# A change to a kernel

A Trainium2 kernel in Tile. Each change is traced through the code before it is run; then its result is given, and at the end why.

## The inputs

From the reference program:

~~~python
D_MODEL = 1024
BATCH = 1
SEQ = 1024
DEPTH = 1
POOL_WINDOWS = (2, 4, 8, 16)
POOL_GROUPS = len(POOL_WINDOWS)
POOL_WIDTH = D_MODEL // 2
POOL_GROUP_DIM = POOL_WIDTH // POOL_GROUPS
HEAD_DIM = 64
N_Q_HEADS = D_MODEL // 128
N_KV_HEADS = 2
Q_PER_KV = N_Q_HEADS // N_KV_HEADS
ATTN_WIDTH = N_Q_HEADS * HEAD_DIM
KV_WIDTH = N_KV_HEADS * HEAD_DIM
WINDOW = 128
BLOCK = WINDOW
ROPE_THETA = 10000.0
N_BRANCHES = 2
IN_COLS = POOL_WIDTH + ATTN_WIDTH + 2 * KV_WIDTH + N_BRANCHES * D_MODEL
SPLITS = (POOL_WIDTH, POOL_WIDTH + ATTN_WIDTH, POOL_WIDTH + ATTN_WIDTH + KV_WIDTH,
          POOL_WIDTH + ATTN_WIDTH + 2 * KV_WIDTH)
N_GROUPS = 4
EXPERTS_PER_GROUP = 8
N_EXPERTS = N_GROUPS * EXPERTS_PER_GROUP
TOP_K = 2
D_EXPERT = D_MODEL // 2
MOE_BLOCK = 128
ALPHA = (2 * DEPTH) ** 0.25
BETA = (8 * DEPTH) ** -0.25
LN_EPS = 1e-5
kernel_name = "hybrid_pool_bandattn_hiermoe_encoder"
_drawn_inputs = setup_inputs
def setup_inputs(seed: int = 0) -> dict:
    key = jax.random.key(seed)
    ks = jax.random.split(key, 24)
    n = jax.random.normal
    f32 = jnp.float32
    C = POOL_GROUP_DIM
    return {
        "x": n(ks[0], (BATCH, SEQ, D_MODEL), f32),
        "w_in": n(ks[1], (DEPTH, D_MODEL, IN_COLS), f32) * D_MODEL ** -0.5,
        "b_in": 0.02 * n(ks[2], (DEPTH, IN_COLS), f32),
        "w_pool_mix": n(ks[3], (DEPTH, POOL_GROUPS, C, C), f32) * C ** -0.5,
        "b_pool_mix": 0.02 * n(ks[4], (DEPTH, POOL_GROUPS, C), f32),
        "pool_scale": 1.0 + 0.1 * n(ks[5], (DEPTH, POOL_WIDTH), f32),
        "attn_sink": 0.5 * n(ks[6], (DEPTH, N_Q_HEADS), f32),
        "w_pool_br": n(ks[7], (DEPTH, POOL_WIDTH, D_MODEL), f32) * POOL_WIDTH ** -0.5,
        "w_attn_br": n(ks[8], (DEPTH, ATTN_WIDTH, D_MODEL), f32) * ATTN_WIDTH ** -0.5,
        "w_o": n(ks[9], (DEPTH, D_MODEL, D_MODEL), f32) * D_MODEL ** -0.5 * BETA,
        "ln1_g": 1.0 + 0.02 * n(ks[10], (DEPTH, D_MODEL), f32),
        "ln1_b": 0.02 * n(ks[11], (DEPTH, D_MODEL), f32),
        "w_router_group": n(ks[12], (DEPTH, D_MODEL, N_GROUPS), f32) * D_MODEL ** -0.5,
        "b_router_group": 0.01 * n(ks[13], (DEPTH, N_GROUPS), f32),
        "w_router_expert": n(ks[14], (DEPTH, D_MODEL, N_EXPERTS), f32) * D_MODEL ** -0.5,
        "b_router_expert": 0.01 * n(ks[15], (DEPTH, N_EXPERTS), f32),
        "w_gate": n(ks[16], (DEPTH, N_EXPERTS, D_MODEL, D_EXPERT), f32) * D_MODEL ** -0.5,
        "w_up": n(ks[17], (DEPTH, N_EXPERTS, D_MODEL, D_EXPERT), f32) * D_MODEL ** -0.5,
        "w_down": n(ks[18], (DEPTH, N_EXPERTS, D_EXPERT, D_MODEL), f32) * D_EXPERT ** -0.5 * BETA,
        "ln2_g": 1.0 + 0.02 * n(ks[19], (DEPTH, D_MODEL), f32),
        "ln2_b": 0.02 * n(ks[20], (DEPTH, D_MODEL), f32),
    }
def setup_inputs(seed=0):
    import zlib
    import numpy as np
    out = dict(_drawn_inputs(seed))
    spreads = {}
    factors = {'b_in': 5.678,
     'b_pool_mix': 5.576,
     'attn_sink': 29.696,
     'b_router_group': 28.661,
     'b_router_expert': 23.646,
     'ln2_g': 8.05,
     'ln2_b': 8.368}
    for name, (base, spread) in spreads.items():
        noise = np.random.default_rng([zlib.crc32(name.encode()), seed]).standard_normal(out[name].shape)
        drawn = base * np.exp(spread * noise) if base else spread * noise
        out[name] = __import__('jax').numpy.asarray(drawn.astype(out[name].dtype))
    for name, factor in factors.items():
        out[name] = (out[name] * factor).astype(out[name].dtype)
    return out
~~~

## The kernel

This version passes the check below. Parts that the changes do not touch are left out, as marked.

~~~python
import math
from contextlib import ExitStack
import numpy as np
import concourse.bass as bass
import concourse.tile as tile
from concourse import mybir
from concourse.bass import ds
from concourse._compat import with_exitstack
F32 = mybir.dt.float32
F32R = mybir.dt.float32r
BF = mybir.dt.bfloat16
I32 = mybir.dt.int32
# ... lines 13 to 15 left out
PSUM = bass.MemoryType.PSUM
DRAM = bass.MemoryType.DRAM
S = 1024
D = 1024
NT = S // 128
KT = D // 128
HD = 64
# ... lines 23 to 26 left out
NE = 32
DE = 512
ALPHA = 2.0 ** 0.25
EPS = 1e-5
OVF_MAX = 40
FIXED = 4
NV = NE - FIXED
CAP_UNIT = 8
CAPS = [128] * 5 + [112, 104, 104, 96, 96, 88, 80, 80] + [72] * 4 + [64] * 10 + [32]
# ... lines 36 to 47 left out
):
# ... lines 49 to 53 left out
    w_pool_br, w_attn_br, w_o, ln1_g, ln1_b, ln2_g, ln2_b = (
# ... lines 55 to 57 left out
    act, dve, pe, pool, sp = nc.scalar, nc.vector, nc.tensor, nc.gpsimd, nc.sync
    const = ctx.enter_context(tc.tile_pool(name="const", bufs=1))
    big = ctx.enter_context(tc.tile_pool(name="big", bufs=NBIG))
    dram = ctx.enter_context(tc.tile_pool(name="dram", bufs=1, space=DRAM))
    ctx.enter_context(tc.manual_schedule())
    def bigtile(shape, dt, name):
        return big.tile(shape, dt, name=name, tag="b")
    def bcast(ap, n, parts=128):
        return bass.AP(tensor=ap.tensor, offset=ap.offset, ap=[[0, parts], [1, n]])
    x1d = dram.tile([S + 128, D], F32, name="x1d")
    accd = dram.tile([S + 128, D], F32, name="accd")
    tabd = dram.tile([RANKS * NE, 2], I32, name="tabd")
    ident = const.tile([128, 128], F32, name="ident")
# ... lines 71 to 79 left out
        pe.matmul(ps, lh, rh, start=first, stop=False)
        pe.matmul(ps, lh, rl, start=False, stop=False)
        pe.matmul(ps, ll, rh, start=False, stop=last)
    HALF = [slice(0, 512), slice(512, 1024)]
# ... lines 84 to 88 left out
    attc = pa.enter_context(tc.tile_pool(name="attc", bufs=1, reuse_waits="tile"))
    attp = pa.enter_context(tc.tile_pool(name="attw", bufs=1, reuse_waits="tile"))
    pap = pa.enter_context(tc.tile_pool(name="pap", bufs=1, space=PSUM, reuse_waits="tile"))
# ... lines 92 to 117 left out
    XP = {}
    def x_turn(i, kk):
        tag, bufs = (("s", 2), (f"pT{i % 2}", 1))[kk]
        XP[i, kk] = pap.tile([128, 4, 128], F32, name="xT", tag=tag, bufs=bufs)
# ... lines 122 to 124 left out
    def x_split(i, kk):
        sl = slice(i * 128, (i + 1) * 128)
# ... lines 127 to 132 left out
        for kk in range(2):
# ... lines 134 to 146 left out
        ps = pap.tile([128, 256], F32, name="kvp", tag="mt"[i % 2])
# ... lines 148 to 167 left out
        ps = pap.tile([128, 2, NKV, 128], F32, name="kTp", tag="o")
# ... lines 169 to 173 left out
    def wkv_split(q, eng=dve):
        sl = slice(2 * q, 2 * q + 2)
# ... lines 176 to 178 left out
    for kk in range(2):
# ... lines 180 to 213 left out
        ps = pap.tile([128, 4, 128], F32, name="qTp", tag="t")
# ... lines 215 to 218 left out
    SC, PR, ST, PT, OP, RS = {}, {}, {}, {}, {}, {}
    def krange(b):
        return max(b - 1, 0), min(b + 1, NT - 1)
    def score(n):
# ... lines 223 to 226 left out
        ps = pap.tile([128, 384], F32, name="sc", tag="s", bufs=2)
# ... lines 228 to 235 left out
            ST[b] = attp.tile([128, 4, NH], F32, name="st", bufs=3)
        st = ST[b]
# ... lines 238 to 241 left out
    def exps(n):
# ... lines 243 to 245 left out
        ps, st = SC[n], ST[b]
        p = attp.tile([128, 384], F32, name="p", bufs=2)
        act.activation(p[:, :nk * 128], ps[:, :nk * 128], AF.Exp, bias=st[:, 1, h:h + 1],
                       scale=HD ** -0.5, accum_out=st[:, 2, h:h + 1])
# ... lines 250 to 254 left out
        for kt in range(k1 - k0 + 1):
# ... lines 256 to 275 left out
    def pv(b, kv, kt):
# ... lines 277 to 281 left out
        st = vS[:, k0 + kt, kv].rearrange("p a d -> p (a d)")
# ... lines 283 to 290 left out
    def norm_a(b):
        st = ST[b]
        dve.tensor_add(st[:, 3, :], sinkb, st[:, 1, :])
        act.activation(st[:, 3, :], st[:, 3, :], AF.Exp)
    def norm_b(b):
        st = ST[b]
# ... lines 297 to 318 left out
    def wq_split(h, part):
        if part == 0:
            wqh[h], wql[h] = [bigtile([128, 4, 512], F32R, f"wq{a}{h}") for a in "hl"]
        sl = slice(2 * part, 2 * part + 2)
# ... lines 323 to 333 left out
    def hl_part(key, q):
# ... lines 335 to 337 left out
        sl = slice(2 * q, 2 * q + 2)
# ... lines 339 to 341 left out
    def gate_fill(n, k):
        if k == 0:
            if n == 0:
                graw[0] = bigtile([128, FILLS, 512], F32, "graw")
            GF[0] = pap.tile([128, 512], F32, name="gf", tag="m")
        c, half = divmod(n, 2)
        hl = WH["g", c]
        mm3(GF[0], (hl[:, 0, k, :], hl[:, 1, k, :]), xpair(k, HALF[half]), k == 0, k == KT - 1)
        if k == KT - 1:
            act.activation(graw[0][:, n, :], GF[0], AF.Identity, bias=bch[:, 12 + c:13 + c])
    def mask_setup():
        dve.tensor_copy(identb, ident)
        dve.tensor_copy(maskb, maskf)
        dve.tensor_scalar(nsinkb, sinkb, -1.0, None, op0=ALU.mult)
# ... lines 356 to 367 left out
    ORDER = {
        "T": [1.05, 1.15, 2.08, 2.48, 5.03, 5.05, 6.05, 7.15],
        "S": [-2.17, -0.94, -0.07, 1.12, 2.01, 2.37, 3.99, 5.04],
# ... lines 371 to 380 left out
        "gate": [-20.41, -17.84, -16.04, -15.58, -15.52],
# ... lines 382 to 384 left out
    def at(b, name, q, fn, *args):
        STEPS.append((NH * b + ORDER[name][q], len(STEPS), fn, args))
    def first(name, q, fn, *args):
        STEPS.append((NH * (FIRST[name][q] - 8.7), len(STEPS), fn, args))
    for i in range(NT):
        if i > 1:
            first("x", i, transpose_x, i)
        first("kv", i, kv_proj, i)
        first("kv_split", i, kv_split, i)
        first("k_turn", i, k_transpose, i)
    for q in range(4):
        first("wq", q, wq_split, q // 2, q % 2)
    for b in range(2):
        for k in range(KT):
            first(f"q{b}", k, q_proj, b, k)
    first("q0_split", 0, q_split, 0)
    for q in range(2):
        first("q0_turn", q, q_transpose, 0, q)
    first("misc", 0, mask_setup)
    first("misc", 1, o_tiles)
    for b in range(NT + FILLS):
        for k in range(KT):
            if b >= NT:
                at(b, "q", k, gate_fill, b - NT, k)
            elif b > 1:
# ... lines 410 to 412 left out
        if b >= NT:
            name = ("gate", "gate2")[b - NT]
# ... lines 415 to 422 left out
        for h in range(NH):
            n = b * NH + h
            at(b, "T", h, p_transpose, n)
            at(b, "S", h, score, n)
# ... lines 427 to 441 left out
    gp = pb.enter_context(tc.tile_pool(name="gp", bufs=1, reuse_waits="tile"))
    gpp = pb.enter_context(tc.tile_pool(name="gpp", bufs=2, space=PSUM, reuse_waits="tile"))
# ... lines 444 to 447 left out
    sp.dma_start(cnt, bass.AP(tensor=c_cnt.tensor, offset=c_cnt.offset, ap=[[0, 128], [1, 64]]))
# ... lines 449 to 464 left out
    def channels(key, half):
        ps = gpp.tile([128, 512], F32, name="gps", bufs=3)
        hl = WH[key]
        for k in range(KT):
            mm3(ps, (hl[:, 0, k, :], hl[:, 1, k, :]), xpair(k, HALF[half]), k == 0, k == KT - 1)
        return ps
    def branch(key, act_hi, act_lo, half):
        ps = gpp.tile([128, 512], F32, name="yps", bufs=3)
        hl = WH[key]
        for g in range(4):
            mm3(ps, (hl[:, 0, g, :], hl[:, 1, g, :]),
                (act_hi[g // 2][:, g % 2, HALF[half]], act_lo[g // 2][:, g % 2, HALF[half]]),
# ... lines 477 to 484 left out
    def pool_setup():
# ... lines 486 to 489 left out
        P["h"] = [bigtile([128, 2, S], F32R, f"ph{j}") for j in range(2)]
        P["l"] = [bigtile([128, 2, S], F32R, f"pl{j}") for j in range(2)]
    W2 = S + 16
    def pool_window(j):
# ... lines 494 to 497 left out
        for s in range(j + 1):
            dst = gp.tile([128, W2], F32, name="wsum", bufs=2)
            a, b_ = (1, 0) if s == 0 else (d // 2, d // 2)
            lo, hi = lo + a, hi - b_
            dve.tensor_add(dst[:, lo:hi], src[:, lo - a:hi - a], src[:, lo + b_:hi + b_])
            src = dst
            d *= 2
        pooled = gp.tile([128, S], F32, name="pooled")
        dve.scalar_tensor_tensor(pooled, src[:, 8:8 + S], 1.0 / w, u[:, 8:8 + S],
                                 op0=ALU.mult, op1=ALU.subtract)
        e = gp.tile([128, 16], F32, name="edge")
        for sl, c0, n in ((0, 0, w // 2), (8, S - w // 2 + 1, w // 2 - 1)):
            if n <= 0:
                continue
            dve.tensor_mul(e[:, sl:sl + n], src[:, 8 + c0:8 + c0 + n], cnt[:, j, sl:sl + n])
            dve.tensor_sub(pooled[:, c0:c0 + n], e[:, sl:sl + n], u[:, 8 + c0:8 + c0 + n])
        hl = bigtile([128, 2, S], F32R, "poolhl")
        split(hl[:, 0], hl[:, 1], pooled)
        P["pooled", j] = hl
    def pool_mix(j):
        hl, mix = P["pooled", j], WH["mix"]
        m = gp.tile([128, S], F32, name="pooled")
        for half in range(2):
            ps = gpp.tile([128, 512], F32, name="yps", bufs=3)
            mm3(ps, (mix[:, 0, j, :], mix[:, 1, j, :]), (hl[:, 0, HALF[half]], hl[:, 1, HALF[half]]),
                True, True)
            dve.tensor_scalar(m[:, HALF[half]], ps, pmb[:, 0, j:j + 1], pmb[:, 1, j:j + 1],
                              op0=ALU.add, op1=ALU.mult)
        split(P["h"][j // 2][:, j % 2], P["l"][j // 2][:, j % 2], m)
    SG = {}
    def project(s):
        kind, j = steps[s]
        last = s + 1 == len(steps)
        if kind == "u":
            dst = gp.tile([128, W2], F32, name="u")
            P["u", j] = dst
            pool.memset(dst[:, 0:8], 0.0)
            pool.memset(dst[:, 8 + S:], 0.0)
            dst, fn, bcol = dst[:, 8:8 + S], AF.Identity, j
        else:
            dst = gp.tile([128, S], F32, name="sig", bufs=2)
            fn, bcol = AF.Sigmoid, 4 + (8 if kind == "a" else 0) + j
            SG[s] = dst
        for half in range(2):
            if 2 * s + half < FILLS:
                act.activation(dst[:, HALF[half]], graw[0][:, 2 * s + half, :], fn)
            else:
                ps = channels(("g", s), half)
                act.activation(dst[:, HALF[half]], ps, fn, bias=bch[:, bcol:bcol + 1])
            if half == 0 and s:
# ... lines 548 to 554 left out
    def combine(s):
# ... lines 556 to 560 left out
        if s == 0:
            for q in range(4):
                mg[q] = bigtile([128, KT, 256], F32, f"mg{q}")
        for half in range(2):
            yps = branch(("b", s), oh if kind == "a" else P["h"], ol if kind == "a" else P["l"], half)
            if kind == "p":
                dve.tensor_mul(sig[:, HALF[half]], yps, sig[:, HALF[half]])
            for q in range(2):
                m = mg[2 * half + q][:, j, :]
                sq = sig[:, half * 512 + q * 256:half * 512 + (q + 1) * 256]
# ... lines 571 to 575 left out
    def load_wo(j):
        wo.append(bigtile([128, 2, D], F32, f"wo{j}"))
        sp.dma_start(wo[j], w_o[j * 256:(j + 1) * 256].rearrange("(k p) c -> p k c", p=128))
    def split_wo(j, eng=None):
        if j == len(woh):
            woh.append(bigtile([128, 2, D], F32R, f"woh{j}"))
            wol.append(bigtile([128, 2, D], F32R, f"wol{j}"))
            act.activation(woh[j], wo[j], AF.Copy)
        if eng != act:
            (eng or dve).tensor_sub(wol[j], wo[j], f(woh[j]))
    tri = const.tile([128, 2, 128], BF, name="tri")
    pay = const.tile([128, NT, 2, 2], I32, name="pay")
    ovc = const.tile([128, 8, NE], F32, name="ovc")
    ordc = const.tile([128, 3 * NV], F32, name="ordc")
    crow = const.tile([128, 1], F32, name="crow")
    ahot = const.tile([128, NT, NE], BF, name="ahot")
    def routing_setup():
        trif = bigtile([128, 2, 128], F32, "trif")
# ... lines 594 to 596 left out
        sp.dma_start(ovc.rearrange("p j e -> p (j e)"), bcast(c_ovf, 8 * NE))
        sp.dma_start(ordc, bcast(c_ord, 3 * NV))
        sp.dma_start(crow, c_row)
        tab0 = bigtile([128, RANKS * NE // 128, 2], I32, "tab0")
        sp.dma_start(tab0, c_tab)
        sp.dma_start(tabd.rearrange("(p n) c -> p n c", p=128), tab0)
        zt = bigtile([128, D], F32, "zt")
        pool.memset(zt, 0.0)
        sp.dma_start(x1d[S:S + 128], zt)
        sp.dma_start(accd[S:S + 128], zt)
# ... lines 607 to 630 left out
    def m_split(i, k0=0, k1=KT):
        if i not in MS:
            MS[i] = bigtile([128, 2, KT, 128], F32R, "mhl")
        hl = MS[i]
        src = mg[i // 2][:, k0:k1, (i % 2) * 128:(i % 2) * 128 + 128]
        act.activation(hl[:, 0, k0:k1], src, AF.Copy)
# ... lines 637 to 644 left out
    rp_ = pc.enter_context(tc.tile_pool(name="rp", bufs=1, reuse_waits="tile"))
    rpp = pc.enter_context(tc.tile_pool(name="rpp", bufs=2, space=PSUM, reuse_waits="tile"))
    ln_gb = rp_.tile([128, 2, D], F32, name="ln_gb")
    ln_g, ln_b = ln_gb[:, 0], ln_gb[:, 1]
    wr = rp_.tile([128, KT, 36], F32, name="wr")
# ... lines 650 to 652 left out
    sp.dma_start(br[:, 0:4], bcast(b_rg, 4))
    sp.dma_start(br[:, 4:36], bcast(b_re, 32))
    rc = rp_.tile([128, 48], F32, name="rc")
    sp.dma_start(rc, bass.AP(tensor=c_route.tensor, offset=c_route.offset, ap=[[0, 128], [1, 48]]))
    rev4, rev8 = rc[:, 0:4], rc[:, 4:12]
    gbT = rp_.tile([128, 2, KT], F32, name="gbT")
    sp.dma_start(gbT[:, 0], ln1_g.rearrange("(k p) -> p k", p=128))
    sp.dma_start(gbT[:, 1], ln1_b.rearrange("(k p) -> p k", p=128))
    sp.dma_start(ln_g, bcast(ln1_g, D))
    sp.dma_start(ln_b, bcast(ln1_b, D))
    eio = rp_.tile([1, NE], BF, name="eio")
    lgc = rp_.tile([128, 2, 36], F32, name="lgc")
    wg = rp_.tile([128, KT, 36], F32, name="wg")
    def logit_setup():
# ... lines 667 to 670 left out
        for c in (1, 0):
            dve.tensor_mul(wg, wr, gbT[:, c, :, None].to_broadcast([128, KT, 36]))
            dve.tensor_reduce(s2[:, c], wg.rearrange("p k c -> p c k"), axis=AX.X, op=ALU.add)
        ps = rpp.tile([128, 2, 36], F32, name="lgcp", tag="lp", bufs=1)
        pe.matmul(ps, ones, s2, start=True, stop=True)
        dve.tensor_copy(lgc[:, 0], ps[:, 0])
        dve.tensor_add(lgc[:, 1], ps[:, 1], br)
    def rstd_of(r, v, t):
        dve.tensor_scalar(v, v, EPS, 0.5, op0=ALU.add, op1=ALU.mult)
        ti = t.bitcast(I32)
        dve.tensor_scalar(ti, v.bitcast(I32), 1, None, op0=ALU.logical_shift_right)
        dve.tensor_scalar(r.bitcast(I32), ti, -1.0, float(0x5F3759DF - 0x400000 - 2 ** 31), op0=ALU.mult,
                          op1=ALU.add)
        for _ in range(3):
            dve.scalar_tensor_tensor(t, r, v, r, op0=ALU.mult, op1=ALU.mult)
            dve.scalar_tensor_tensor(r, t, 1.5, r, op0=ALU.subtract, op1=ALU.mult)
    XR, Z, X1 = {}, {}, {}
    def load_xr(i):
        XR[i] = rp_.tile([128, D], F32, name="xr", bufs=2)
        sp.dma_start(XR[i], x[i * 128:(i + 1) * 128])
    def out_proj(i, k0, k1):
# ... lines 692 to 694 left out
        for a, b in [(k0, k1)] if i == 0 else [(k, k + 1) for k in range(k0, k1)]:
            for half, k in [(half, k) for half in range(2) for k in range(a, b)]:
                mm3(Z[i][half], (hl[:, 0, k, :], hl[:, 1, k, :]),
                    (woh[k // 2][:, k % 2, HALF[half]], wol[k // 2][:, k % 2, HALF[half]]),
                    k == 0, k == KT - 1)
    def residual(i):
        r = rp_.tile([128, D], F32, name="r", bufs=3)
        st = rp_.tile([128, 2, 6], F32, name="bnst", bufs=2)
        for half in range(2):
            dve.scalar_tensor_tensor(r[:, HALF[half]], XR[i][:, HALF[half]], ALPHA, Z[i][half],
                                     op0=ALU.mult, op1=ALU.add)
        for half in range(2):
            dve.bn_stats(st[:, half, :], r[:, HALF[half]])
        mv = rp_.tile([128, 8], F32, name="mv", bufs=2)
        dve.bn_aggr(mv[:, 0:2], st)
        rstd_of(mv[:, 2:3], mv[:, 1:2], mv[:, 3:4])
        dve.scalar_tensor_tensor(mv[:, 4:5], mv[:, 0:1], -1.0, mv[:, 2:3], op0=ALU.mult, op1=ALU.mult)
        lt = rp_.tile([128, 36], F32, name="lt", bufs=2)
        dve.scalar_tensor_tensor(lt, lgc[:, 0], mv[:, 4:5], lgc[:, 1], op0=ALU.mult, op1=ALU.add)
        X1[i], MV1[i], LT[i] = r, mv, lt
    def norm1(i):
        x1, mv = X1[i], MV1[i]
        act.activation(x1, x1, AF.Identity, scale=mv[:, 2:3], bias=mv[:, 4:5])
        scale1(i, pool, slice(0, D))
    def scale1(i, eng, sl):
        x1 = X1[i]
        eng.tensor_mul(x1[:, sl], x1[:, sl], ln_g[:, sl])
        eng.tensor_add(x1[:, sl], x1[:, sl], ln_b[:, sl])
# ... lines 723 to 725 left out
    def scale_acc(i):
        ACC[i] = rp_.tile([128, D], F32, name="acc", bufs=1)
        act.activation(ACC[i], X1[i], AF.Copy, scale=ALPHA)
    def store_acc(i):
        sp.dma_start(accd[i * 128:(i + 1) * 128], ACC[i])
    MV1, LT, XT1, LP = {}, {}, {}, {}
    def r_transposed(i):
        XT1[i] = rp_.tile([128, KT, 128], F32, name="x1T")
        for kk in range(2):
            ps = rpp.tile([128, 4, 128], F32, name="x1Tp", bufs=2)
            for c in range(4):
                k = 4 * kk + c
                pe.transpose(ps[:, c, :], X1[i][:, k * 128:(k + 1) * 128], ident)
            act.activation(XT1[i][:, 4 * kk:4 * kk + 4, :], ps, AF.Copy)
    def logits(i):
        LP[i] = rpp.tile([128, 36], F32, name="lp", bufs=1)
        for k in range(KT):
            pe.matmul(LP[i], XT1[i][:, k, :], wg[:, k, :], start=(k == 0), stop=(k == KT - 1))
    RT = {}
    def route_a(i):
        lg = rp_.tile([128, 36], F32, name="lg")
        dve.scalar_tensor_tensor(lg, LP[i], MV1[i][:, 2:3], LT[i], op0=ALU.mult, op1=ALU.add)
# ... lines 748 to 754 left out
        def first(x, m, rev, scr, k, h):
            dve.scalar_tensor_tensor(scr, x, m, rev, op0=ALU.is_ge, op1=ALU.mult)
            dve.tensor_reduce(k, scr, axis=AX.X, op=ALU.max)
            dve.tensor_scalar(h, scr, k, None, op0=ALU.is_equal)
        dve.tensor_reduce(v[0], G, axis=AX.X, op=ALU.max)
        dve.tensor_scalar(v[7], v[0], -1.0, None, op0=ALU.mult)
        act.activation(ex, G, AF.Exp, bias=v[7], accum_out=v[2])
        first(G, v[0], rev4, c4, v[1], hg)
        em = rp_.tile([128, NG, EPG], F32, name="em")
        dve.tensor_mul(em, lg[:, 4:36].rearrange("p (g e) -> p g e", g=NG),
                       hg[:, :, None].to_broadcast([128, NG, EPG]))
        dve.tensor_reduce(sel, em.rearrange("p g e -> p e g"), axis=AX.X, op=ALU.add)
        dve.tensor_reduce(v[3], sel, axis=AX.X, op=ALU.max)
        first(sel, v[3], rev8, c8, v[4], hot[:, 0])
        dve.scalar_tensor_tensor(sel, hot[:, 0], -3.0e38, sel, op0=ALU.mult, op1=ALU.add)
        dve.tensor_reduce(v[5], sel, axis=AX.X, op=ALU.max)
        act.activation(v[8], v[3], AF.Exp, scale=-1.0, bias=v[5])
        first(sel, v[5], rev8, c8, v[6], hot[:, 1])
        a = rp_.tile([128, 2, NG, EPG], F32, name="ah", bufs=2)
        ash = [128, 2, NG, EPG]
        dve.tensor_mul(a, hg[:, None, :, None].to_broadcast(ash), hot[:, :, None, :].to_broadcast(ash))
        dve.scalar_tensor_tensor(v[9], v[8], 1.0, v[2], op0=ALU.add, op1=ALU.mult)
        av = a.rearrange("p c g e -> p c (g e)")
        dve.tensor_add(ahot[:, i, :], av[:, 0], av[:, 1])
        dve.reciprocal(v[9], v[9])
# ... lines 780 to 789 left out
    def route_b(i):
        rk, av = RT[i]
        idf = rp_.tile([128, 2], F32, name="idf")
        for c in range(2):
            dve.scalar_tensor_tensor(av[:, c], rk, 1.0, av[:, c], op0=ALU.mult, op1=ALU.mult,
                                     accum_out=idf[:, c:c + 1])
        idx = rp_.tile([128, 2], I32, name="idx", bufs=4)
        dve.tensor_copy(idx, idf)
        for c in range(2):
            pool.memset(spacer, 0.0)
            st = pool.indirect_dma_start(
                out=tabd, out_offset=bass.IndirectOffsetOnAxis(ap=idx[:, c:c + 1], axis=0),
                in_=pay[:, i, c, :], in_offset=None)
            for prev in SCAT:
                tc.declare_no_dep(st.ins, prev.ins, reason="each row has one writer")
            SCAT.append(st)
# ... lines 806 to 809 left out
    for q, r in enumerate(list(range(1, 7)) + [0] + list(range(7, WIDE))):
        if few and q % 3 != 2:
            order.append(few.pop(0))
        order.append(r)
    RANK = {FIXED + q: r for q, r in enumerate(order + few + [NV - 1])}
    TWICE = next(p for p in RANK if RANK[p] == 0)
    ROWS = {p: CAPS[RANK[p]] if p in RANK else 128 for p in range(NE)}
    ROWS["v"], ROWS["o"] = SECOND, 128
    EXP = {p: p for p in range(FIXED)}
    BLOCKS = []
    for p in range(NE):
        BLOCKS.append((p, p))
        if p == TWICE:
            BLOCKS.append(("v", p))
    SEQ, prev = [], None
    for b, p in BLOCKS:
        SEQ += [(b, p, c) for c in range(4)] + ([prev + (4,), prev + (5,)] if prev else [])
        prev = b, p
    SEQ += [prev + (4,), prev + (5,)]
    LOADS = []
    for b, p, c in SEQ:
        if (p, c) not in LOADS:
            LOADS.append((p, c))
    GA = 3
    ASIDE = {5: [("sg", 1, 1), ("h", 1, 1), ("xin", GA, 2)], 7: [("hT", 2, 2)] * 2, 11: [("y", 2, 2)] * 2}
# ... lines 835 to 837 left out
    W = {}
    CUTS = {k: 2 for k in LOADS[-4:]}
    def load_chunk(key, e, eng=sp, aside=None):
# ... lines 841 to 845 left out
        n = src.shape[1]
        W[key], k = [], 0
        if not aside:
            t, m = bigtile(list(src.shape), F32, "we"), n // CUTS.get(key, 1)
            W[key] = [(t[:, q:q + m], slice(q, q + m)) for q in range(0, n, m)]
        for tag, bufs, m in aside or []:
            W[key].append((mp.tile([128, m] + list(src.shape[2:]), F32, name=tag, bufs=bufs), slice(k, k + m)))
            k += m
        for t, sl in W[key]:
            eng.dma_start(t, src[:, sl, :])
    WS = {}
    def w_split(key, low=True, high=True):
        if high:
            WS[key] = [bigtile([128, 2, D] if key[1] > 3 else [128, 4, DE], F32R, "we" + a) for a in "hl"]
        hi, lo = WS[key]
        for raw, sl in W[key]:
            if high:
                act.activation(hi[:, sl], raw, AF.Copy)
            if low:
                dve.tensor_sub(lo[:, sl], raw, f(hi[:, sl]))
    loaded = [0]
    def load_to(n, eng=sp):
        while loaded[0] < min(n, len(LOADS)):
            key = LOADS[QUEUE[loaded[0]]]
            expert(key[0])
            load_chunk(key, EXP[key[0]], eng, ASIDE.get(QUEUE[loaded[0]]))
            loaded[0] += 1
    def expert(p):
        if p not in EXP:
            EXP[p] = nc.values_load(perm[0:1, RANK[p]:RANK[p] + 1], engines=[mybir.EngineType.SP], min_val=FIXED,
# ... lines 876 to 879 left out
    for i in range(NT):
# ... lines 881 to 899 left out
        out_proj(i, kb, KT)
# ... lines 901 to 919 left out
    tabv = tabd.rearrange("(r e) c -> r e c", e=NE)
# ... lines 921 to 923 left out
    for q in range(1, AHEAD):
        w_split(LOADS[q], low=False)
    slots = const.tile([128, FIXED, 2], I32, name="slots")
    sp.dma_start(slots, tabv[0:128, 0:FIXED, :])
# ... lines 928 to 932 left out
    cnf = const.tile([128, NE], F32, name="cnf")
    dve.tensor_copy(cnf, cn)
    perm = const.tile([128, NV], I32, name="perm")
    rk28 = const.tile([128, NV], F32, name="rk28")
    novi = const.tile([128, 1], I32, name="novi")
# ... lines 938 to 941 left out
    dve.tensor_tensor(osq, key[:, None, :].to_broadcast(sq), key[:, :, None].to_broadcast(sq), op=ALU.is_gt)
    dve.tensor_reduce(rk28, osq, axis=AX.X, op=ALU.add)
    dve.tensor_tensor(osq, rk28[:, None, :].to_broadcast(sq), ordc[:, 2 * NV:, None].to_broadcast(sq),
                      op=ALU.is_equal)
    dve.tensor_mul(osq, osq, ordc[:, None, NV:2 * NV].to_broadcast(sq))
    dve.tensor_reduce(key, osq, axis=AX.X, op=ALU.add)
# ... lines 948 to 951 left out
    mp = pd.enter_context(tc.tile_pool(name="mp", bufs=2, reuse_waits="tile"))
    mpp = pd.enter_context(tc.tile_pool(name="mpp", bufs=1, space=PSUM, reuse_waits="tile"))
    OV = {}
    def overflow_setup():
        rk = rk28
        cap = mp.tile([128, NE], F32, name="cap", bufs=1)
        pool.memset(cap[:, :FIXED], float(NE * ROWS[0]))
        pool.memset(cap[:, FIXED:], float(CAPS[-1] // CAP_UNIT))
        steps = [q for q, d in [(q, CAPS[q - 1] - CAPS[q]) for q in range(1, NV)] + [(1, ROWS["v"])]
                 for _ in range(d // CAP_UNIT)]
        for n, q in enumerate(steps):
            dve.scalar_tensor_tensor(cap[:, FIXED:], rk, float(q), cap[:, FIXED:], op0=ALU.is_lt, op1=ALU.add)
            if n % 3 == 2:
                yield
        dve.tensor_scalar(cap[:, FIXED:], cap[:, FIXED:], float(NE * CAP_UNIT), None, op0=ALU.mult)
        ct = mp.tile([128, NE], F32, name="ct", bufs=1)
        dve.tensor_add(ct, cnf, ovc[:, 0, :])
        sh = [128, 8, NE]
        yield
        dve.tensor_add(ovc, ovc, cap[:, None, :].to_broadcast(sh))
        yield
        val = mp.tile(sh, F32, name="val", bufs=1)
        dve.tensor_tensor(val, ovc, ct[:, None, :].to_broadcast(sh), op=ALU.is_lt)
        yield
        pos = mp.tile([128, 8 * NE], F32, name="pos", bufs=1)
        vflat = val.rearrange("p j e -> p (j e)")
        dve.tensor_tensor_scan(pos, vflat, vflat, 0.0, op0=ALU.add, op1=ALU.bypass)
        yield
        dve.tensor_copy(novi, pos[:, 8 * NE - 1:])
        dve.tensor_mul(pos, pos, vflat)
        ctr = mp.tile([128, 1], F32, name="ctr", bufs=1)
        pool.memset(ctr, 1.0)
        OV.update(pos=pos, val=vflat, ctr=ctr)
    def overflow_next():
        v = mp.tile([128, 1], F32, name="ov", bufs=1)
        e = mp.tile([128, 1], I32, name="oe", bufs=1)
        ix = mp.tile([128, 1], I32, name="oix", bufs=1)
        dve.scalar_tensor_tensor(OV["val"], OV["pos"], OV["ctr"], ovc.rearrange("p j e -> p (j e)"),
                                 op0=ALU.is_equal, op1=ALU.mult, accum_out=v)
        dve.tensor_scalar(OV["ctr"], OV["ctr"], 1.0, None, op0=ALU.add)
        dve.tensor_copy(e, v)
        dve.tensor_scalar(e, e, NE - 1, None, op0=ALU.bitwise_and)
        dve.tensor_scalar(v, v, crow, None, op0=ALU.add)
        dve.tensor_copy(ix, v)
        return e, ix
    XIN, XT, H, HT, IDX = {}, {}, {}, {}, {}
# ... lines 998 to 1017 stand in the diff
            return
        expert(p)
        r0, n = (128 if b == "v" else 0), ROWS[b]
        IDX[b] = mp.tile([128, 2], I32, name="psl", bufs=8)
        sp.dma_start(IDX[b][:n], tabv[r0:r0 + n, ds(EXP[p], 1), :].rearrange("r o c -> r (o c)"))
    def gather(b):
        n = ROWS[b]
        XIN[b] = mp.tile([128, D], F32, name="xin", bufs=GA)
        pool.indirect_dma_start(out=XIN[b][:n], out_offset=None, in_=x1d,
                                in_offset=bass.IndirectOffsetOnAxis(ap=IDX[b][:n, 0:1], axis=0))
    def x_transpose(b):
        n = ROWS[b]
        XT[b] = mp.tile([128, 2, KT, 128], F32R, name="xinT", bufs=1)
        for kk in range(2):
            ps = mpp.tile([128, 4, 128], F32, name="xtp", bufs=2)
            for c in range(4):
                k = 4 * kk + c
# ... lines 1035 to 1041 stand in the diff
    GU, YP, LOW, SGT = {}, {}, {}, {}
    def chunk(b, p, c):
        wh, wl = WS[p, c]
        n = ROWS[b]
        if c < 4:
            t = c // 2
            if c % 2 == 0:
                GU[b, t] = mpp.tile([128, DE], F32, name=("gate", "up")[t])
# ... lines 1050 to 1056 stand in the diff
        else:
            if c == 4:
                YP[b] = [mpp.tile([128, 512], F32, name="yp", bufs=2) for _ in range(2)]
            for k in range(2):
# ... lines 1061 to 1073 stand in the diff
        SGT[b] = mp.tile([128, DE], F32, name="sg", bufs=1)
        act.activation(SGT[b][:n], GU[b, 0][:n], AF.Silu)
    def hidden(b):
        n = ROWS[b]
        if few_rows(b):
            add_low(GU[b, 1], LOW[b, 1])
        else:
            gated(b)
        sg = SGT[b]
        H[b] = mp.tile([128, DE], F32, name="h", bufs=1)
        dve.tensor_mul(H[b][:n], GU[b, 1][:n], sg[:n])
    def h_transpose(b):
        n = ROWS[b]
        ps = mpp.tile([128, 4, 128], F32, name="htp")
        for c in range(4):
# ... lines 1089 to 1095 stand in the diff
    def low_y(b):
        LOW[b, "y"] = mp.tile([64, D], F32R, name="lowy", tag="y", bufs=2)
        for half in range(2):
            take_low(LOW[b, "y"][:, HALF[half]], YP[b][half])
# ... lines 1100 to 1116 stand in the diff
        place(*BLOCKS[q])
        gather(BLOCKS[q][0])
    load_to(L4, pool)
    x_transpose(0)
    w_split(LOADS[2], high=False)
    load_to(NBIG + len(ASIDE) - AHEAD, pool)
    NB = len(BLOCKS)
    ORD = {b: q for q, (b, p) in enumerate(BLOCKS)}
    for q in range(2, FIXED):
        place(*BLOCKS[q])
    last = {}
    for t, (b, p, c) in enumerate(SEQ):
        last[LOADS.index((p, c))] = t
    def unsplit(n):
        return sum(k >= n for k in ASIDE)
    SPLIT, room, q = [], [], 0
    for t, (b, p, c) in enumerate(SEQ):
        q = max(q, LOADS.index((p, c)))
        SPLIT.append(min(q + AHEAD + 1, len(LOADS) - (t < len(SEQ) - 2)))
        n = SPLIT[t - 1] if t else AHEAD
        room.append(NBIG - 2 * sum(last[k] >= t for k in range(SPLIT[t])) + n + unsplit(n))
    split_ = [AHEAD]
    def run_ahead(t):
        while split_[0] < SPLIT[t]:
            w_split(LOADS[split_[0]])
            split_[0] += 1
        n = SPLIT[t - 1] if t else AHEAD
        load_to(min([room[t] + SPLIT[t] + unsplit(SPLIT[t]) - n - unsplit(n)] + room[t + 1:] +
                    [max(SPLIT[t] + NEAR, FULL)]))
    waiting, pieces = [], overflow_setup()
    for t, (b, p, c) in enumerate(SEQ):
        if c not in LATE:
            run_ahead(t)
        chunk(b, p, c)
        if waiting and c == 1:
            add_y(waiting[0])
            finish(waiting.pop())
        o = ORD[b]
        nxt = [u[0] for u in BLOCKS[o + 1:o + 1 + GA]] + [None] * GA
        if few_rows(b):
            if c in (1, 3):
                low_part(b, c // 2)
            if c == 3:
                add_low(GU[b, 0], LOW[b, 0])
                gated(b)
        if c == 3:
            if not few_rows(b):
                hidden(b)
            if nxt[0] is not None:
                x_transpose(nxt[0])
            if few_rows(b):
                hidden(b)
        if c == 4 and nxt[0] is not None:
            h_transpose(nxt[0])
        if t == 5:
            h_transpose(0)
        if t == 2:
            for q in range(2, GA):
# ... lines 1175 to 1200 stand in the diff
        ev = nc.values_load(e[0:1, 0:1], engines=[mybir.EngineType.SP], min_val=0, max_val=NE - 1)
        for c in range(6):
            load_chunk(("o", c), ev)
        IDX["o"] = mp.tile([128, 2], I32, name="psl", bufs=8)
        pool.indirect_dma_start(out=IDX["o"], out_offset=None, in_=tabd,
                                in_offset=bass.IndirectOffsetOnAxis(ap=ix, axis=0))
        gather("o")
        x_transpose("o")
        for c in range(4):
            w_split(("o", c))
            chunk("o", "o", c)
        hidden("o")
        h_transpose("o")
        for c in (4, 5):
# ... lines 1215 to 1279 stand in the diff
_OUTS = [((1, 1024, 1024), 'float32')]
def _constants():
    p = np.arange(128)
    f32 = np.float32
    c = {}
    c["c_ident"] = np.eye(128, dtype=f32)
    inv = (f32(10000.0) ** (-np.arange(0, HD, 2, dtype=f32) / f32(HD))).astype(f32)
    ang = np.arange(S, dtype=f32)[:, None] * inv[None, :]
    cos, sin = np.cos(ang).astype(f32), np.sin(ang).astype(f32)
    c["c_rope"] = np.stack([np.concatenate([cos, cos], 1), np.concatenate([-sin, sin], 1)], 1)
    mask = np.zeros((128, 2, 128), f32)
    mask[:, 0] = np.where(p[None, :] < p[:, None], f32(-1e30), f32(0))
    mask[:, 1] = np.where(p[None, :] > p[:, None], f32(-1e30), f32(0))
    c["c_mask"] = mask
    cnt = np.ones((4, 16), f32)
    for g in range(4):
        w = 2 << g
        for t in range(w // 2):
            cnt[g, t] = f32(1) / f32(t + w // 2)
        for n in range(w // 2 - 1):
            t = S - w // 2 + 1 + n
            cnt[g, 8 + n] = f32(1) / f32(S - (t - w // 2))
    c["c_cnt"] = cnt.reshape(-1)
    route = np.zeros(48, f32)
    route[0:4] = 4 - np.arange(4)
    route[4:12] = 8 - np.arange(8)
    route[12:44] = np.arange(32) / 32
    c["c_route"] = route
    tri = np.zeros((128, 2, 128), f32)
    tri[:, 0] = np.where(p[:, None] < p[None, :], 32.0, 0.0)
# ... lines 1310 to 1312 left out
    tab[:, :, 0] = S + (np.arange(RANKS) % 128)[:, None]
# ... lines 1314 to 1321 left out
    c["c_row"] = (S * NE + NE * p.astype(f32))[:, None].copy()
    return c
def kernel(**inputs):
# ... lines 1325 to 1332 left out
    for name, a in given.items():
        arrays[f"in_{name}_dram"] = a
        args.append(nc.dram_tensor(f"in_{name}_dram", a.shape, _mybir.dt.from_np(a.dtype), kind="ExternalInput").ap())
    for i, (shape, dtype) in enumerate(_OUTS):
        dt = _mybir.dt.from_np(np.dtype(dtype))
        args.append(nc.dram_tensor(f"out_{i}_dram", shape, dt, kind="ExternalOutput").ap())
# ... lines 1339 to 1343 left out
~~~

## The check

Each version is built for the chip and then run in the instruction-level simulator with its race detector on. The run must end, and the outputs must be finite and agree with the reference within bounds. A version can fail by a data race, a semaphore race, a deadlock, NaN or inf, wrong values, a read of memory that it has not written, or a refusal by the build. The simulator fills memory that was never written with NaN and refuses most reads of bytes that still belong to an earlier tile. Tile gives a tile its slot at its first write; tiles of one tag take their slots in the order in which the code first writes them, while other ready work may be reordered; a deadlock over slots is found when the kernel is built.

## Change 1, to the kernel above

~~~diff
--- before.py
+++ after.py
@@ -998,20 +998,23 @@
     identr = const.tile([64, 64], F32R, name="identr")
     act.activation(identr, ident[:64, :64], AF.Copy)
     def few_rows(b):
-        return ROWS[b] == 64
-    def side_by_side(t, kt):
-        return t.rearrange("p a k n -> p (a k n)")[:, :kt * 128].rearrange("p (k a n) -> p k a n", a=2, n=64)
+        return ROWS[b] <= 64
+    def side_by_side(t, kt, n):
+        return t.rearrange("p a k n -> p (a k n)")[:, :kt * 2 * n].rearrange("p (k a n) -> p k a n", a=2, n=n)
     def pairs(ps, t, k, w, first, last):
         wh, wl = w
+        n = t.shape[-1]
         if not last:
-            pe.matmul(ps, t[:, k], wh, start=first, stop=False)
-        pe.matmul(ps[:64], t[:, k, 0], wl, start=False, stop=False)
+            pe.matmul(ps[:2 * n], t[:, k], wh, start=first, stop=False)
+        pe.matmul(ps[:n], t[:, k, 0], wl, start=False, stop=False)
         if last:
-            pe.matmul(ps, t[:, k], wh, start=False, stop=True)
+            pe.matmul(ps[:2 * n], t[:, k], wh, start=False, stop=True)
     def take_low(dst, ps):
-        act.activation(dst, ps[64:], AF.Copy)
+        n = dst.shape[0]
+        act.activation(dst, ps[n:2 * n], AF.Copy)
     def add_low(ps, low):
-        pe.matmul(ps[:64], identr, low, start=False, stop=True, skip_group_check=True)
+        n = low.shape[0]
+        pe.matmul(ps[:n], identr[:n, :n], low, start=False, stop=True, skip_group_check=True)
     def place(b, p):
         if p < FIXED:
             IDX[b] = slots[:, p, :]
@@ -1035,7 +1038,7 @@
                 pe.transpose(ps[:, c, :n], XIN[b][:n, k * 128:(k + 1) * 128], ident[:n, :n])
             sl = slice(4 * kk, 4 * kk + 4)
             if few_rows(b):
-                t = side_by_side(XT[b], KT)
+                t = side_by_side(XT[b], KT, n)
                 split(t[:, sl, 0], t[:, sl, 1], ps[:, :, :n])
             else:
                 split(XT[b][:, 0, sl, :n], XT[b][:, 1, sl, :n], ps[:, :, :n])
@@ -1050,7 +1053,7 @@
             for k in range(4):
                 kk = 4 * (c % 2) + k
                 if few_rows(b):
-                    pairs(GU[b, t], side_by_side(XT[b], KT), kk, (wh[:, k, :], wl[:, k, :]), kk == 0, kk == KT - 1)
+                    pairs(GU[b, t], side_by_side(XT[b], KT, n), kk, (wh[:, k, :], wl[:, k, :]), kk == 0, kk == KT - 1)
                     continue
                 mm3(GU[b, t][:n], (XT[b][:, 0, kk, :n], XT[b][:, 1, kk, :n]), (wh[:, k, :], wl[:, k, :]),
                     kk == 0, kk == KT - 1)
@@ -1061,13 +1064,13 @@
                 kk = 2 * (c - 4) + k
                 for half in range(2):
                     if few_rows(b):
-                        pairs(YP[b][half], side_by_side(HT[b], 4), kk, (wh[:, k, HALF[half]], wl[:, k, HALF[half]]),
+                        pairs(YP[b][half], side_by_side(HT[b], 4, n), kk, (wh[:, k, HALF[half]], wl[:, k, HALF[half]]),
                               kk == 0, kk == 3)
                         continue
                     mm3(YP[b][half][:n], (HT[b][:, 0, kk, :n], HT[b][:, 1, kk, :n]),
                         (wh[:, k, HALF[half]], wl[:, k, HALF[half]]), kk == 0, kk == 3)
     def low_part(b, t):
-        LOW[b, t] = mp.tile([64, DE], F32R, name="low", tag=("sg", "h")[t], bufs=1)
+        LOW[b, t] = mp.tile([ROWS[b], DE], F32R, name="low", tag=("sg", "h")[t], bufs=1)
         take_low(LOW[b, t], GU[b, t])
     def gated(b):
         n = ROWS[b]
@@ -1089,7 +1092,7 @@
             pe.transpose(ps[:, c, :n], H[b][:n, c * 128:(c + 1) * 128], ident[:n, :n])
         HT[b] = mp.tile([128, 2, 4, 128], F32R, name="hT")
         if few_rows(b):
-            t = side_by_side(HT[b], 4)
+            t = side_by_side(HT[b], 4, n)
             split(t[:, :, 0], t[:, :, 1], ps[:, :, :n])
         else:
             split(HT[b][:, 0, :, :n], HT[b][:, 1, :, :n], ps[:, :, :n])
@@ -1100,17 +1103,109 @@
     def add_y(b):
         for half in range(2):
             add_low(YP[b][half], LOW[b, "y"][:, HALF[half]])
+    Y = {}
+    def weighted(b, n):
+        Y[b] = mp.tile([128, D], F32, name="y", bufs=2)
+        for half in range(2):
+            act.activation(Y[b][:n, HALF[half]], YP[b][half][:n], AF.Copy, scale=IDX[b][:n, 1:2].bitcast(F32))
     def finish(b):
         n = ROWS[b]
-        y = mp.tile([128, D], F32, name="y", bufs=2)
-        g = IDX[b][:n, 1:2].bitcast(F32)
+        weighted(b, n)
+        pool.indirect_dma_start(out=accd, out_offset=bass.IndirectOffsetOnAxis(ap=IDX[b][:n, 0:1], axis=0),
+                                in_=Y[b][:n], in_offset=None, compute_op=ALU.add)
+    A, B = BLOCKS[-2][0], BLOCKS[-1][0]
+    NA, NB_ = ROWS[A], ROWS[B]
+    assert NA <= 96 and NB_ == 32
+    R, MV = {}, {}
+    fx = const.tile([128, 2], F32, name="fx")
+    fxi = const.tile([128, 1], I32, name="fxi")
+    fxf = const.tile([128, 2], F32, name="fxf")
+    epst = const.tile([128, 1], F32, name="epst")
+    epst2 = const.tile([128, 1], F32, name="epst2")
+    pool.memset(fx, 0.0)
+    pool.memset(epst, EPS)
+    GROUPS = ((0, 1), (2, 3), (4, 5), (6, 7, "f"))
+    for q, grp in enumerate(GROUPS):
+        t = const.tile([128, len(grp), 6], F32, name=f"mv{q}")
+        for k, i in enumerate(grp):
+            MV[i] = t, k
+    LG = []
+    def place_again():
+        v = fx.bitcast(I32)
+        sp.dma_start(v[:NA], tabv[0:NA, ds(EXP[A], 1), :].rearrange("r o c -> r (o c)"))
+        sp.dma_start(v[96:], tabv[0:NB_, ds(EXP[B], 1), :].rearrange("r o c -> r (o c)"))
+        sp.dma_start(IDX[B][NB_:2 * NB_], tabv[0:NB_, ds(EXP[B], 1), :].rearrange("r o c -> r (o c)"))
+    SAME = {}
+    def same_tokens():
+        m = mp.tile([128, D], F32, name="same", tag="xin", bufs=GA)
+        dve.tensor_scalar(fxi, fx.bitcast(I32)[:, 0:1], S - 1, None, op0=ALU.bitwise_and)
+        dve.tensor_copy(fxf[:, 0:1], fxi)
+        dve.tensor_copy(fxf[:2 * NB_, 1:2], IDX[B][:2 * NB_, 0:1])
+        dve.tensor_copy(m[:, 0:128], fxf[:, 0:1].to_broadcast([128, 128]))
+        ps = mpp.tile([128, 128], F32, name="fxp", tag="htp")
+        pe.transpose(ps, m[:, 0:128], ident)
+        for q, n in ((0, NA), (1, 2 * NB_)):
+            SAME[q] = m[:n, 128 * (q + 1):128 * (q + 2)]
+            dve.tensor_scalar(SAME[q], ps[:n], fxf[:n, q:q + 1], None, op0=ALU.is_equal)
+    def load_rows():
+        t = bigtile([128, 2, D], F32, "ln_gb2")
+        LG.extend([t[:, 0], t[:, 1]])
+        sp.dma_start(LG[0], bcast(ln2_g, D))
+        sp.dma_start(LG[1], bcast(ln2_b, D))
+        for i in range(0, NT, 2):
+            t = bigtile([128, 2, D], F32, "r2")
+            for q in range(2):
+                R[i + q] = t[:, q]
+                sp.dma_start(R[i + q], accd[(i + q) * 128:(i + q + 1) * 128])
+        R["f"] = mp.tile([128, D], F32, name="rf", tag="xin", bufs=GA)
+        pool.indirect_dma_start(out=R["f"], out_offset=None, in_=accd,
+                                in_offset=bass.IndirectOffsetOnAxis(ap=fxi, axis=0))
+    def col(i, c):
+        t, k = MV[i]
+        return t[:, k, c:c + 1]
+    JUNK = []
+    def stats_act(i):
+        if not JUNK:
+            JUNK.append(mp.tile([128, D], F32, name="junk", tag="xin", bufs=GA))
+        junk = JUNK[0]
+        act.activation(junk, R[i], AF.Copy, scale=-1.0 / (32 * D), accum_out=col(i, 4))
+        act.activation(col(i, 0), col(i, 4), AF.Copy, scale=-32.0)
+        act.activation(junk, R[i], AF.Square, scale=1.0 / 32, bias=col(i, 4), accum_out=col(i, 1))
+    def stats_dve(i):
+        t, k = MV[i]
+        st = mp.tile([128, 2, 6], F32, name="bnst2", bufs=1)
+        for c in range(2):
+            dve.bn_stats(st[:, c, :], R[i][:, HALF[c]])
+        dve.bn_aggr(t[:, k, 0:2], st)
+    def root(mv):
+        act.activation(mv[:, :, 3], mv[:, :, 1], AF.Sqrt, bias=epst)
+        act.activation(mv[:, :, 5], mv[:, :, 1], AF.Copy, scale=-0.5, bias=-0.5 * EPS)
+    def rstd2(mv):
+        r, t, u = mv[:, :, 2], mv[:, :, 3], mv[:, :, 5]
+        dve.reciprocal(r, t)
+        dve.tensor_mul(t, r, r)
+        dve.tensor_mul(t, t, u)
+        dve.scalar_tensor_tensor(r, t, 1.5, r, op0=ALU.add, op1=ALU.mult)
+    def scale(i):
+        dve.scalar_tensor_tensor(R[i], R[i], col(i, 0), LG[0], op0=ALU.subtract, op1=ALU.mult)
+    def shift(i, sl=slice(0, D)):
+        dve.scalar_tensor_tensor(R[i][:, sl], R[i][:, sl], col(i, 2), LG[1][:, sl], op0=ALU.mult, op1=ALU.add)
+    def finish2(i):
+        for sl in HALF if i == NT - 1 else [slice(0, D)]:
+            shift(i, sl)
+            sp.dma_start(out[i * 128:(i + 1) * 128, sl], R[i][:, sl])
+    def put_rows(rows, dst=out):
+        pool.indirect_dma_start(out=dst, out_offset=bass.IndirectOffsetOnAxis(ap=rows, axis=0), in_=R["f"],
+                                in_offset=None)
+    def mv_of(q):
+        return MV[GROUPS[q][0]][0]
+    FP = {}
+    def fix_rows(q):
+        b, n = ((A, NA), (B, 2 * NB_))[q]
         for half in range(2):
-            if half and b == BLOCKS[-1][0]:
-                dve.tensor_scalar(y[:n, HALF[half]], YP[b][half][:n], g, None, op0=ALU.mult)
-            else:
-                act.activation(y[:n, HALF[half]], YP[b][half][:n], AF.Copy, scale=g)
-        pool.indirect_dma_start(out=accd, out_offset=bass.IndirectOffsetOnAxis(ap=IDX[b][:n, 0:1], axis=0),
-                                in_=y[:n], in_offset=None, compute_op=ALU.add)
+            if q == 0:
+                FP[half] = mpp.tile([128, DE], F32, name=("gate", "up")[half])
+            pe.matmul(FP[half], SAME[q], Y[b][:n, HALF[half]], start=(q == 0), stop=(q == 1))
     PLACE, FULL, NEAR = 6, 90, 5
     LATE = (3, 4)
     for q in range(2):
@@ -1175,26 +1270,57 @@
                 gather(BLOCKS[q][0])
         if c in LATE:
             run_ahead(t)
+        if t == len(SEQ) - 10:
+            same_tokens()
         if c == 3:
             for u in range(o + PLACE if o else FIXED, min(o + PLACE + 1, NB)):
                 place(*BLOCKS[u])
+                if u == NB - 1:
+                    place_again()
             if nxt[GA - 1] is not None:
                 gather(nxt[GA - 1])
             if o >= NB - 18:
                 next(pieces, None)
         if c == 5:
-            if few_rows(b):
+            if b == A:
+                weighted(A, NA)
+                act.activation(epst2, epst, AF.Sqrt)
+                stats_act(1)
+            elif b == B:
+                weighted(B, 2 * NB_)
+            elif few_rows(b):
                 low_y(b)
                 waiting.append(b)
             else:
                 finish(b)
-    assert next(pieces, 0) == 0
-    ln_gb2 = bigtile([128, 2, D], F32, "ln_gb2")
-    ln_g2, ln_b2 = ln_gb2[:, 0], ln_gb2[:, 1]
-    sp.dma_start(ln_g2, bcast(ln2_g, D))
-    sp.dma_start(ln_b2, bcast(ln2_b, D))
-    epst = const.tile([128, 1], F32, name="epst")
-    pool.memset(epst, EPS)
+            if o == NB - 3:
+                load_rows()
+    assert next(pieces, 0) == 0 and not waiting
+    for q in range(2):
+        fix_rows(q)
+    stats_dve(0)
+    root(mv_of(0))
+    scale(0)
+    scale(1)
+    rstd2(mv_of(0))
+    finish2(0)
+    finish2(1)
+    for half in range(2):
+        dve.tensor_add(R["f"][:, HALF[half]], R["f"][:, HALF[half]], FP[half])
+    put_rows(fxi, accd)
+    for q in range(1, len(GROUPS)):
+        for i in (2, 3, "f", 4, 5, 6, 7)[(0, 2, 5)[q - 1]:(2, 5, 7)[q - 1]]:
+            stats_act(i)
+        root(mv_of(q))
+    for q in range(1, len(GROUPS)):
+        for i in GROUPS[q]:
+            scale(i)
+        rstd2(mv_of(q))
+        for i in GROUPS[q]:
+            if i != "f":
+                finish2(i)
+    shift("f")
+    put_rows(fxi)
     nov = nc.values_load(novi[0:1, 0:1], min_val=0, max_val=OVF_MAX)
     with tc.For_i(0, nov, 1):
         e, ix = overflow_next()
@@ -1215,65 +1341,17 @@
             w_split(("o", c))
             chunk("o", "o", c)
         finish("o")
+        dve.tensor_scalar(fxi, IDX["o"][:, 0:1], S - 1, None, op0=ALU.bitwise_and)
+        R["f"] = mp.tile([128, D], F32, name="rf", tag="xin", bufs=GA)
+        pool.indirect_dma_start(out=R["f"], out_offset=None, in_=accd,
+                                in_offset=bass.IndirectOffsetOnAxis(ap=fxi, axis=0))
+        stats_dve("f")
+        root(mv_of(-1))
+        scale("f")
+        rstd2(mv_of(-1))
+        shift("f")
+        put_rows(fxi)
     pd.close()
-    lp2 = ctx.enter_context(tc.tile_pool(name="lp2", bufs=2, reuse_waits="tile"))
-    R = {}
-    for i in range(0, NT, 2):
-        t = bigtile([128, 2, D], F32, "r2")
-        for q in range(2):
-            R[i + q] = t[:, q]
-            sp.dma_start(R[i + q], accd[(i + q) * 128:(i + q + 1) * 128])
-    MV = {}
-    for i0 in range(0, NT, 2):
-        MV[i0] = lp2.tile([128, 2, 6], F32, name="mv2", bufs=NT // 2)
-    def col(i, c):
-        return MV[i - i % 2][:, i % 2, c:c + 1]
-    def stats_act(i):
-        junk = lp2.tile([128, D], F32, name="junk", bufs=1)
-        act.activation(junk, R[i], AF.Copy, scale=-1.0 / (32 * D), accum_out=col(i, 4))
-        act.activation(col(i, 0), col(i, 4), AF.Copy, scale=-32.0)
-        act.activation(junk, R[i], AF.Square, scale=1.0 / 32, bias=col(i, 4), accum_out=col(i, 1))
-    def stats_dve(i):
-        st = lp2.tile([128, 2, 6], F32, name="bnst2")
-        for c in range(2):
-            dve.bn_stats(st[:, c, :], R[i][:, HALF[c]])
-        dve.bn_aggr(MV[i - i % 2][:, i % 2, 0:2], st)
-    def root(i0):
-        mv = MV[i0]
-        act.activation(mv[:, :, 3], mv[:, :, 1], AF.Sqrt, bias=epst)
-        act.activation(mv[:, :, 5], mv[:, :, 1], AF.Copy, scale=-0.5, bias=-0.5 * EPS)
-    def rstd2(i0):
-        mv = MV[i0]
-        r, t, u = mv[:, :, 2], mv[:, :, 3], mv[:, :, 5]
-        dve.reciprocal(r, t)
-        dve.tensor_mul(t, r, r)
-        dve.tensor_mul(t, t, u)
-        dve.scalar_tensor_tensor(r, t, 1.5, r, op0=ALU.add, op1=ALU.mult)
-    def scale(i):
-        dve.scalar_tensor_tensor(R[i], R[i], col(i, 0), ln_g2, op0=ALU.subtract, op1=ALU.mult)
-    def finish2(i):
-        for sl in HALF if i == NT - 1 else [slice(0, D)]:
-            dve.scalar_tensor_tensor(R[i][:, sl], R[i][:, sl], col(i, 2), ln_b2[:, sl], op0=ALU.mult, op1=ALU.add)
-            sp.dma_start(out[i * 128:(i + 1) * 128, sl], R[i][:, sl])
-    act.activation(lp2.tile([128, 1], F32, name="rt"), epst, AF.Sqrt)
-    stats_dve(0)
-    stats_act(1)
-    root(0)
-    stats_dve(2)
-    stats_act(3)
-    root(2)
-    scale(0)
-    for i in range(4, NT):
-        stats_act(i)
-        if i % 2:
-            root(i - 1)
-    for i0 in range(0, NT, 2):
-        if i0:
-            scale(i0)
-        scale(i0 + 1)
-        rstd2(i0)
-        finish2(i0)
-        finish2(i0 + 1)
 _INS = ['x', 'w_in', 'b_in', 'w_pool_mix', 'b_pool_mix', 'pool_scale', 'attn_sink', 'w_pool_br',
         'w_attn_br', 'w_o', 'ln1_g', 'ln1_b', 'w_router_group', 'b_router_group', 'w_router_expert',
         'b_router_expert', 'w_gate', 'w_up', 'w_down', 'ln2_g', 'ln2_b']
~~~

### Trace

1. The diff, in order.
- `few_rows` becomes `<= 64`. `side_by_side`, `pairs`, `take_low`, `add_low` and `low_part` take their width from n or from a shape (tags `sg`, `h`, PSUM `gate`/`up`/`yp`).
- `finish` is cut into `weighted` (tag `y`, 2 slots) plus the scatter.
- New constants: `fx`, `fxi`, `fxf`, `epst`, `epst2`, `mv0..3`.
- New or moved helpers: `place_again`, `same_tokens` (tags `xin`, `htp`), `load_rows` (5 big tiles, one `xin`), the layer-norm helpers, `put_rows`, `fix_rows` (PSUM `gate`/`up`).
- Main loop: calls at Z4, at c == 3, at c == 5. Blocks A and B no longer scatter.
- The tail runs before the overflow loop, and each overflow trip redoes its rows. `lp2` and the old tail are removed.

2. Which blocks are A, B and the third last, Z? CAPS has 5+8+4+10+1 = 28 entries: ranks 13 to 16 are 72 rows, 17 to 26 are 64, 27 is 32. The lines setting `few` and `WIDE` are left out; with the ten 64-row ranks in `few` and 17 wide ones, the pops at `q % 3 != 2` fall on q = 0,1,3,4,6,7,9,10,12,13, which empties `few`. So `order` ends 13, 14, 15, 16, then rank 27. A is 72 rows, B is 32, Z is 72; this fits `assert NA <= 96 and NB_ == 32`. If those left-out lines chose otherwise, the assert and `not waiting` cover only part.

3. Does A lose a low part at c == 5? A has 72 rows, so it takes `mm3` with all three products into YP; `weighted(A, NA)` is complete.

4. B with n = 32. `side_by_side` for XT covers 8*2*32 = 512 columns of 2048, viewed [128, 8, 2, 32]. `t[:, k]` gives 64 stationary columns: hi then lo. The first matmul has start and writes ps[0:64]; the wl product goes to ps[0:32]; the last writes 64 rows again. All rows read later are thus written. `take_low` reads ps[32:64] into partitions 0:32, a legal quadrant start; `add_low` uses `identr[:32, :32]`. The start matmul clears quadrants 0 and 1, exactly the two used. For n = 64 every expression reduces to the old one.

5. B's down product has no `add_y`. YP[B][0:32] holds hi*wh + hi*wl and [32:64] holds lo*wh. `weighted(B, 64)` scales both by `IDX[B][:64, 1:2]`; rows 32:64 of that come from the third DMA in `place_again`, issued after `place(B)`. `fix_rows(1)` contracts over 64 rows, so the halves are summed. The low part arrives.

6. Is Z in accd before `load_rows`? Z5 is o == NB-3. Z is not few, so `finish(Z)` runs in the same trip above `load_rows()`; earlier 64-row blocks are finished at a c == 1 before that. accd is a Tile DRAM tile, so loads follow scatters.

7. Timing of `same_tokens`. The end of SEQ is Z4 Z5 B0..B3 A4 A5 B4 B5, so `len(SEQ) - 10` is Z4. `place_again` ran at o = NB-7, c == 3. `fxi` is therefore set before the gather at Z5. `fx` rows 72 to 95 hold the memset zero; no partition of it is unwritten. `fxf[64:, 1]` is unwritten, but the reads use `[:2 * NB_, 1:2]`.

8. Wrong tokens? Padding ids are S + r%128; `& (S - 1)` makes them real tokens. For an A padding row, SAME[0] matches real columns, but its gathered x1d row is the zero row from `x1d[S:S + 128]`, so its Y is zero. (The weight initialisation of `tab` is left out, but the zero row is enough with biasless experts.) B's ids are compared unmasked and 1024+ matches nothing. A token appearing in A and B, or as padding, gets the same full sum in each `fx` row holding it, so repeated scatter rows carry equal data. The Trainium skill says a repeated plain-copy row keeps one writer's data, and every writer here has the same bytes. Harmless.

9. `xin` slots (3), first writes: XIN[Z], XIN[A], XIN[B], `same`, `rf`, `junk`. `same` at Z4 needs XIN[Z], consumed at the preceding block's c == 3; `rf` at Z5 needs XIN[A], consumed at Z3; `junk` at A5 needs XIN[B], consumed at A3. In the overflow loop XIN["o"] and the new `rf` need two of the three slots of `same`, `junk` and the old `rf`, all finished. No cycle.

10. `y` slots: Y(Z), Y(A), Y(B) over two; Y(B) waits for Z's scatter only. `psl` has 8: the last eight blocks stay, and "o" displaces NB-8. `htp` is taken after h_transpose(A) and freed by the two compares before h_transpose(B) at A4. FP takes `gate`/`up` after B's hidden.

11. Big tiles: could five tiles held from Z5 starve the last splits? Eight chunks remain (B0-3, A4-5, B4-5). Their already split tiles feed PE without needing r2, and each consumed chunk returns two slots. With about five raws, five held tiles and two for the next split, roughly 12 slots are needed for progress. NBIG is left out; the earlier phases hold four mg, four wo, four woh and four wol tiles, mg and the pair hi/lo being live together. No cycle appears.

12. ACT at A5: `stats_act(1)` waits for R[1], the second r2 pair member; that tile precedes later splits in tag order, so it does not depend on them. DVE reads one PSUM input in `tensor_add(R["f"], ..., FP)`: legal. Both fp32 matmuls use SBUF operands starting at partition 0.

13. Statistics. col 4 = -mean/32, col 0 = mean, Square((x - mean)/32) summed = var. The slices give (2,3), ("f",4,5), (6,7); group 3's root includes "f". `R["f"]` gets FP before its stats. In the overflow loop, root and rstd2 redo columns for 6 and 7 from kept variances, finite.

14. Ordering on DRAM. `put_rows(fxi, accd)` follows the r2 loads by a WAR on a Tile tensor. `put_rows(fxi)` to `out` overwrites rows that `finish2` writes from SP. The Trainium skill says DMAs on one engine or queue are not ordered and only the completion semaphore orders them, so Tile's WAW tracking must place the wait. `out` is a kernel argument, not a pool tile; dependencies are tracked from instruction accesses, but no printed line shows coverage of an argument tensor. This is the open risk.

15. Space: the constants add some hundred bytes, `bnst2` is 48 bytes, everything else sits in existing tags. The removed `lp2` came after `pd.close()`.

16. Weighing: no certain fault was found. The riskiest access is the Pool scatter to `out` over SP's writes; the build's WAW tracking on `out` is what should close it, and a data race is the likeliest failure if it does not. Slot pressure from r2 ranks next. The forecast is a pass.

Verdict before the run: it passes the check (chance of passing: 66 in 100).

### Result

The version passed the check.

## Why change 1 passed

A near version read memory that it had not written, or went out of bounds:

~~~text
RuntimeError: Attempt to read data for sbuf tensor fxi_5571 (id: 557) accessed memory that's uninitialized
~~~

From that version to this one:

~~~diff
--- before.py
+++ after.py
@@ -1271,5 +1271,5 @@
         if c in LATE:
             run_ahead(t)
-        if t == len(SEQ) - 7:
+        if t == len(SEQ) - 10:
             same_tokens()
         if c == 3:
~~~

The easiest break is order of first use. `load_rows` gathers with `ap=fxi`, and the only writer of `fxi` before that gather is `dve.tensor_scalar(fxi, ...)` in `same_tokens`. SEQ ends Z4 Z5 B0 B1 B2 B3 A4 A5 B4 B5, where A and B are `BLOCKS[-2][0]` and `BLOCKS[-1][0]` and Z is the block before A. `len(SEQ) - 10` is therefore Z4, one trip ahead of Z5, where `if o == NB - 3:` under `if c == 5:` calls `load_rows()`.

In the near version `len(SEQ) - 7` is B1, two trips after Z5, so the gather is written first. Nothing has stored into `fxi` and no earlier write exists to wait for. The message names `fxi_5571` as uninitialized. It does not name the reader; the gather in `load_rows` is the likely one, since the other earlier-looking use, `dve.tensor_copy(fxf[:, 0:1], fxi)`, follows the write. The deciding rule comes from the message and the check: an index tile whose bytes were never written may as a rule not be read.

Z4 is also not too early: `place_again` runs at o = NB-7, c == 3, and `fx` is fully set by `pool.memset(fx, 0.0)`. The near version on a chip: not run.

The trace in hindsight. The forecast was right. Step 7 decided it: it placed `len(SEQ) - 10` at Z4 and found `fxi` set before the gather at Z5. Step 16 did not rank this as the riskiest access, choosing the scatter to `out`.

Step 1 is false in one item: "New constants: ... `epst`" — `epst` is a moved tile, as the removed tail holds `epst = const.tile([128, 1], F32, name="epst")`.

Step 2 rested on the left-out `few` and `WIDE`, and step 11 on the left-out NBIG. The pass settles, for the simulator, the order of `put_rows(fxi)` after the stores to `out`, and the build settles the slots for the r2 tiles; the order is not settled for the chip.

To carry over. When a call that fills an index tile is placed by a count from the end of an unrolled schedule, lay out the last trips and check that the fill's trip comes before the first DMA that reads that tile.
